# A change to a kernel

A Trainium2 kernel in Tile. Each change is traced through the code before it is run; then its result is given, and at the end why.

## The inputs

From the reference program:

~~~python
D_MODEL = 2048
BATCH = 1
SEQ = 256
DEPTH = 1
N_META = 16
D_MIX = 2 * D_MODEL
D_CONV = D_MIX // 2
CONV_GROUPS = 16
SHORT_CONV_W = 3
D_SSM = D_MIX - D_CONV
SSM_HEAD_DIM = 64
SSM_HEADS = D_SSM // SSM_HEAD_DIM
SSM_GROUPS = 8
SSM_HEADS_PER_GROUP = SSM_HEADS // SSM_GROUPS
SSM_STATE = 128
SSM_CONV_W = 4
CHUNK = 128
SSD_FRONT_PAD = CHUNK - N_META
D_XBC = D_SSM + 2 * SSM_GROUPS * SSM_STATE
D_IN_PROJ = 3 * D_CONV + D_SSM + D_XBC + SSM_HEADS
D_FF = 4 * D_MODEL
EPS = 1e-6
DT_MIN = 1e-3
DT_MAX = 1e-1
kernel_name = "hymba_shortconv_ssd_hybrid_layer"
_first_inputs = setup_inputs
_narrow_inputs = setup_inputs
~~~

The reference program's inputs, by name, type and shape:

~~~text
x: float32 [1, 256, 2048]
meta_tokens: float32 [16, 2048]
w_in: float32 [1, 2048, 12320]
short_conv_w: float32 [1, 3, 2048]
conv_norm_g: float32 [1, 2048]
ssm_conv_w: float32 [1, 4, 4096]
ssm_conv_b: float32 [1, 4096]
dt_bias: float32 [1, 32]
a_log: float32 [1, 32]
d_skip: float32 [1, 32]
ssm_norm_g: float32 [1, 2048]
w_out: float32 [1, 4096, 2048]
pre_mix_g: float32 [1, 2048]
post_mix_g: float32 [1, 2048]
pre_mlp_g: float32 [1, 2048]
post_mlp_g: float32 [1, 2048]
w_ff1: float32 [1, 2048, 8192]
w_ff2: float32 [1, 8192, 2048]
~~~

## The kernel

This version passes the check below.

~~~python
from contextlib import ExitStack
import numpy as np
import concourse.bass as bass
import concourse.tile as tile
from concourse import mybir
from concourse._compat import with_exitstack
F32 = mybir.dt.float32
F32R = mybir.dt.float32r
BF16 = mybir.dt.bfloat16
AF = mybir.ActivationFunctionType
ALU = mybir.AluOpType
AX = mybir.AxisListType
P = 128
D = 2048
SEQ = 256
META = 16
T = SEQ + META
KD = D // P
DFF = 4 * D
NFF = DFF // P
NCONV = 16
NGRP = 8
EPS = 1e-6
NFINE = 3
O_B, O_C, O_V, O_Z, O_X = 0, 2048, 4096, 6144, 8192
O_SB, O_SC, O_DT = 10240, 11264, 12288
V_G0, V_G2, V_GCN, V_GSN, V_SCW, V_CW, V_CB, V_DSK, V_DTB, V_AL = (
    0, 16, 32, 48, 64, 112, 240, 272, 288, 289)
NV = 290
C_ID, C_MASK, C_REP, C_SEL, C_M4, C_OZ, C_HOT, C_NS = (
    0, 128, 256, 384, 392, 396, 397, 403)
NCST = 787
def bc(ap, axis, shape):
    return ap.unsqueeze(axis).broadcast_to(shape)
@with_exitstack
def hymba_layer(ctx: ExitStack, tc: tile.TileContext, ht, x, meta, vec, cst, g1, g3,
                w_in, w_out, w_ff1, w_ff2, out):
    nc = tc.nc
    PSUM = bass.MemoryType.PSUM
    mm = nc.tensor.matmul
    tr = nc.tensor.transpose
    stt = nc.vector.scalar_tensor_tensor
    ts = nc.vector.tensor_scalar
    mul = nc.vector.tensor_mul
    act = nc.scalar.activation
    const = ctx.enter_context(tc.tile_pool(name="const", bufs=1))
    ring = ctx.enter_context(tc.tile_pool(name="ring", bufs=3))
    yctx = ctx.enter_context(ExitStack())
    nrm = yctx.enter_context(tc.tile_pool(name="nrm", bufs=1, side="right"))
    pm = ctx.enter_context(tc.tile_pool(name="pm", bufs=4, space=PSUM))
    pa = ctx.enter_context(tc.tile_pool(name="pa", bufs=3, space=PSUM))
    pn = ctx.enter_context(tc.tile_pool(name="pn", bufs=1, space=PSUM))
    def banks(i):
        if i % 2 == 0:
            return [pm.tile([P, 512], F32, tag="mm", name="mm") for _ in range(4)]
        return ([pa.tile([P, 512], F32, tag="aux", name="mm") for _ in range(3)]
                + [pn.tile([P, 512], F32, tag="n", name="mm")])
    def auxbank():
        return pa.tile([P, 512], F32, tag="aux", name="aux")
    def rsqrt(r, v, t):
        act(t, v, AF.Sqrt)
        nc.vector.reciprocal(r, t)
        stt(t, r, -0.5, v, op0=ALU.mult, op1=ALU.mult)
        mul(t, t, r)
        stt(r, t, 1.5, r, op0=ALU.add, op1=ALU.mult)
    aux, clock = [], [0]
    def later(delay, fn):
        aux.append((clock[0] + delay, fn))
    def chain(steps):
        if steps:
            (delay, fn), rest = steps[0], steps[1:]
            def run():
                fn()
                chain(rest)
            later(delay, run)
    def pump():
        clock[0] += 1
        due = [a for a in aux if a[0] <= clock[0]]
        if due:
            first = min(due, key=lambda a: a[0])
            aux.remove(first)
            first[1]()
    def drain():
        while aux:
            pump()
    def kp(w, k0, nk, c0, n):
        return w[k0 * P:(k0 + nk) * P, c0:c0 + n].rearrange("(k p) n -> p k n", p=P)
    groups = []
    for q in range(4):
        conv, ssm = [("c", q), ("v", q), ("b", q)], [("s", 2 * q), ("s", 2 * q + 1)]
        groups += [("z", q)] + (conv + ssm if q == 0 else ssm + conv)
    pieces = []
    for kind, i in groups:
        for j in range(4):
            if kind == "s":
                segs = [(0, O_X + 256 * i, 256), (256, O_SB + P * i, P), (384, O_SC + P * i, P)]
            else:
                base = {"z": O_Z, "c": O_C, "v": O_V, "b": O_B}[kind]
                segs = [(0, base + 512 * i, 512)]
            pieces.append((4, [(d, d + n, kp(w_in, 4 * j, 4, c, n)) for d, c, n in segs]))
    k_out = [2 * (8 * half + 2 * q + i) for q in range(4) for half in range(2) for i in range(2)]
    k_ff = list(range(0, NFF, 2))
    base_out = len(pieces)
    pieces += [(2, [(0, 1024, kp(w_out, k, 2, 1024 * h, 1024))]) for h in range(2) for k in k_out]
    base_ff1 = len(pieces)
    pieces += [(4, [(0, 512, kp(w_ff1, 4 * j, 4, 512 * n, 512))]) for n in range(16) for j in range(4)]
    base_ff2 = len(pieces)
    pieces += [(2, [(0, 1024, kp(w_ff2, k, 2, 1024 * h, 1024))]) for h in range(2) for k in k_ff]
    parts = {}
    def load(i):
        if i >= len(pieces) or i in parts:
            return
        nk, segs = pieces[i]
        raw, wh, wl = (
            ring.tile([P, 2048], d, tag=t, name=t, bufs=n).rearrange("p (k n) -> p k n", k=nk)
            for t, d, n in (("raw", F32, 3), ("wh", F32R, 3), ("wl", F32R, 2)))
        step = 1 if i < NFINE else nk
        for k in range(0, nk, step):
            ks = slice(k, k + step)
            for lo, hi, src in segs:
                nc.sync.dma_start(raw[:, ks, lo:hi], src[:, ks])
        step = nk // 4 or 1 if i < NFINE or any(b - 3 <= i < b + 4 for b in (base_ff1,)) else max(1, nk // 2)
        for k in range(0, nk, step):
            ks = slice(k, k + step)
            nc.scalar.copy(wh[:, ks], raw[:, ks])
            nc.vector.tensor_sub(wl[:, ks], raw[:, ks], wh[:, ks])
        parts[i] = (wh, wl)
    def piece(i):
        for d in range(3):
            load(i + d)
        return parts.pop(i) if i in parts else None
    vec_sb = const.tile([P, NV], F32, name="vec_sb")
    cst_sb = const.tile([P, NCST], F32, name="cst_sb")
    ident = cst_sb[:, C_ID:C_ID + P]
    ones = const.tile([P, P], F32, name="ones")
    nc.vector.memset(ones, 1.0)
    nsel = nrm.tile([P, 6, 64], F32R, name="nsel")
    hot = nrm.tile([P, 6, P], F32R, name="hot")
    rhl = nrm.tile([P, SEQ], F32R, name="rhl")
    def vcol(i):
        return vec_sb[:, i:i + 1]
    ybuf = yctx.enter_context(tc.tile_pool(name="ybuf", bufs=1, side="right"))
    yt = [ybuf.tile([P, 2, SEQ], F32, tag=f"y{i}", name=f"y{i}") for i in range(16)]
    def scratch(tag, dtype=F32):
        t = nrm.tile([P, 2, SEQ], dtype, tag=tag, name=tag)
        return t.rearrange("p a b -> p (a b)")
    quarters = {}
    def sumsq(q, y2, rows):
        sq, sqh, sql = scratch("sq"), scratch("sqh", F32R), scratch("sql", F32R)
        act(sq, y2.rearrange("p a b -> p (a b)"), AF.Square)
        nc.scalar.copy(sqh, sq)
        nc.vector.tensor_sub(sql, sq, sqh)
        def products():
            if q not in quarters:
                quarters[q] = [pn.tile([P, 512], F32, tag="n", name="nps"), 0]
            ps, n = quarters[q]
            for t in range(2):
                for s_ in (sqh, sql):
                    mm(ps[:64, :SEQ], lhsT=nsel[:, rows[t]], rhs=s_[:, t * SEQ:(t + 1) * SEQ],
                       start=(n == 0), stop=(n == 15))
                    n += 1
            quarters[q][1] = n
            if n == 16:
                norm_rows(q)
                chain([(6 if i == 0 else 1, lambda i=i: norm_apply(q, i)) for i in range(4)])
        later(3, products)
    def norm_rows(q):
        ps = quarters[q][0]
        v = scratch("nv")[:64, :SEQ]
        rt = scratch("nr")[:64]
        r, t = rt[:, :SEQ], rt[:, SEQ:]
        ts(v, ps[:64, :SEQ], EPS, None, op0=ALU.add)
        rsqrt(r, v, t)
        nc.vector.tensor_copy(rhl[:64], r)
        nc.vector.tensor_sub(rhl[32:64], r[32:64], rhl[32:64])
    def norm_apply(q, i):
        rb = auxbank()
        if i < 2:
            y2, gcol, slots = yt[2 * q + i], V_GCN + 4 * q + 2 * i, (2 * i, 2 * i + 1)
        else:
            y2, gcol, slots = yt[8 + 2 * q + i - 2], V_GSN + 4 * q + 2 * (i - 2), (2 + i,)
        for n, slot in enumerate(slots):
            mm(rb[:, n * SEQ:(n + 1) * SEQ], lhsT=hot[:, slot], rhs=rhl, start=True, stop=True)
        for t in range(2):
            n = t if i < 2 else 0
            stt(y2[:, t], y2[:, t], vcol(gcol + t), rb[:, n * SEQ:(n + 1) * SEQ],
                op0=ALU.mult, op1=ALU.mult)
    with ExitStack() as p1:
        xp = p1.enter_context(tc.tile_pool(name="xp", bufs=1, side="right"))
        sp = p1.enter_context(tc.tile_pool(name="sp", bufs=1))
        XH = [xp.tile([P, T], F32R, name=f"XH{k}") for k in range(KD)]
        XL = [xp.tile([P, T], F32R, name=f"XL{k}") for k in range(KD)]
        R0 = xp.tile([P, T], F32, name="R0")
        R0sq = xp.tile([P, T], F32, name="R0sq")
        dtt = xp.tile([P, 4, 32], F32, name="dtt")
        hlx = xp.tile([P, 2, P], F32, name="hlx")
        ah = xp.tile([P, 2, 4, P], F32R, name="ah")
        idb = xp.tile([P, P], BF16, name="idb")
        mkb = xp.tile([P, 4, P], BF16, name="mkb")
        xs0 = sp.tile([P, 2, T], F32, tag="xs", name="hs0", bufs=2)
        hs = [xs0[:, 0], xs0[:, 1]] + [yt[k].rearrange("p a b -> p (a b)")[:, :T] for k in range(2, KD)]
        nc.scalar.dma_start(vec_sb, vec)
        wdt = sp.tile([P, 2, 256], F32, tag="xd", name="wdt").rearrange("p a b -> p (a b)")
        for k in range(KD):
            nc.sync.dma_start(hs[k], ht[k * P:(k + 1) * P, :])
            if k % 4 == 0 and k < 12:
                load(k // 4)
        nc.scalar.dma_start(cst_sb, cst)
        nc.scalar.dma_start(wdt.rearrange("p (k n) -> p k n", k=KD), kp(w_in, 0, KD, O_DT, 32))
        rq = xp.tile([P, 3, 3], F32, name="rq")
        def split_input(k):
            act(XH[k], hs[k], AF.Copy, scale=vcol(V_G0 + k))
            stt(XL[k], hs[k], vcol(V_G0 + k), XH[k].bitcast(F32), op0=ALU.mult, op1=ALU.subtract)
        def norm_input(k):
            xg = sp.tile([P, T], F32, tag="acc", name="xg", bufs=3)
            stt(xg, hs[k], vcol(V_G0 + k), R0, op0=ALU.mult, op1=ALU.mult)
            nc.scalar.copy(XH[k], xg)
            nc.vector.tensor_sub(XL[k], xg, XH[k])
        def input_norms():
            v, r, t = rq[:, 0], rq[:, 1], rq[:, 2]
            nc.vector.memset(v, 0.0)
            for i, (src, n) in enumerate(((meta, META), (x[:P], P), (x[P:], P))):
                xn = ring.tile([P, 2048], F32, tag="raw", name="xn")[:n]
                nc.sync.dma_start(xn, src)
                act(xn, xn, AF.Square, accum_out=v[:n, i:i + 1])
            ts(v, v, 1.0 / D, EPS, op0=ALU.mult, op1=ALU.add)
            rsqrt(r, v, t)
            dg = sp.tile([P, T], F32, tag="th", name="dg", bufs=2)
            ps = auxbank()
            for i, (lo, n) in enumerate(((0, META), (META, P), (META + P, P))):
                ts(dg[:n, lo:lo + n], ident[:n, :n], r[:n, i:i + 1], None, op0=ALU.mult)
                mm(ps[:, lo:lo + n], lhsT=ones[:n], rhs=dg[:n, lo:lo + n], start=True, stop=True)
            nc.scalar.copy(R0, ps[:, :T])
            act(R0sq, R0, AF.Square)
        def small(tag, dtype=F32):
            if tag not in ("e", "d", "sts"):
                return scratch(tag, dtype)
            shape = [P, 2, 256] if tag == "sts" else [P, 4, P]
            t = sp.tile(shape, dtype, tag=tag, name="dt_" + tag, bufs=1 if tag == "sts" else 2)
            return t.rearrange("p a b -> p (a b)")
        dts = {}
        def dt_proj():
            wdh = small("sqh", F32R)
            wdl = small("sql", F32R)
            nc.scalar.copy(wdh, wdt)
            nc.vector.tensor_sub(wdl, wdt, wdh)
            dp = auxbank()
            for k in range(KD):
                ks = slice(32 * k, 32 * (k + 1))
                mm(dp[:32, :T], lhsT=wdh[:, ks], rhs=XH[k], start=(k == 0), stop=False)
                mm(dp[:32, :T], lhsT=wdh[:, ks], rhs=XL[k], start=False, stop=False)
                mm(dp[:32, :T], lhsT=wdl[:, ks], rhs=XH[k], start=False, stop=(k == KD - 1))
            dv = small("sts")[:32, :T]
            mul(dv, dp[:32, :T], R0[:32])
            ts(dv, dv, vec_sb[:32, V_DTB:V_DTB + 1], None, op0=ALU.add)
            dts["dv"] = dv
        def dt_softplus():
            dv = dts["dv"]
            da, ds_, dq, dpo, dt_ = (small(n)[:32, :T] for n in ("sq", "nv", "nr", "e", "d"))
            stt(da, dv, -1.0, dv, op0=ALU.mult, op1=ALU.max)
            act(da, da, AF.Exp, scale=-1.0)
            ts(dq, da, 2.0, None, op0=ALU.add)
            nc.vector.reciprocal(dq, dq)
            mul(ds_, da, dq)
            mul(dq, ds_, ds_)
            ts(dpo, dq, 1.0 / 15.0, None, op0=ALU.mult)
            for n in (13, 11, 9, 7, 5, 3):
                stt(dpo, dpo, 1.0 / n, dq, op0=ALU.add, op1=ALU.mult)
            stt(dpo, dpo, 1.0, ds_, op0=ALU.add, op1=ALU.mult)
            ts(dv, dv, 0.0, None, op0=ALU.max)
            stt(dt_, dpo, 2.0, dv, op0=ALU.mult, op1=ALU.add)
            dts["dt"] = dt_
        def dt_decay():
            dt_ = dts["dt"]
            one1 = small("nr")
            ad, acs = small("sq")[:32, :T], small("nv")
            nc.vector.memset(one1, 1.0)
            nc.vector.memset(acs, 0.0)
            an = sp.tile([32, 1], F32, tag="an", name="an")
            act(an, vec_sb[:32, V_AL:V_AL + 1], AF.Exp)
            ts(ad, dt_, an, -1.0, op0=ALU.mult, op1=ALU.mult)
            for a, b in ((0, META), (META, META + P), (META + P, T)):
                nc.vector.tensor_tensor_scan(acs[:32, a:b], one1[:32, :b - a], ad[:, a:b], 0.0,
                                             op0=ALU.mult, op1=ALU.add)
            dd = small("sts")[:32, :META + P]
            for a, b in ((0, META), (META, META + P)):
                act(dd[:, a:b], acs[:32, a:b], AF.Exp, bias=acs[:32, b - 1:b], scale=-1.0)
            mul(dd, dd, dt_[:, :META + P])
            tq = auxbank()
            tr(tq[:, 0:32], dt_[:, META:META + P], ident[:32, :32])
            tr(tq[:, 32:64], dt_[:, META + P:T], ident[:32, :32])
            tr(tq[:, 64:96], dd[:, META:META + P], ident[:32, :32])
            tr(tq[:META, 96:128], dd[:, :META], ident[:32, :32])
            nc.vector.tensor_copy(dtt[:, 0:3].rearrange("p a b -> p (a b)"), tq[:, 0:96])
            nc.vector.tensor_copy(dtt[:META, 3], tq[:META, 96:128])
            dts["acs"] = acs
        def dt_stack():
            acs = dts["acs"]
            rep = auxbank()
            mm(rep[:, :SEQ], lhsT=cst_sb[:, C_REP:C_REP + P], rhs=acs[:, META:T], start=True, stop=True)
            ahi, alo = small("sqh", F32R)[:, :SEQ], small("sq")[:, :SEQ]
            nc.vector.tensor_copy(ahi, rep[:, :SEQ])
            nc.vector.tensor_sub(alo, rep[:, :SEQ], ahi)
            ahf = ahi.bitcast(F32)
            m4 = cst_sb[:, C_M4:C_M4 + 4]
            nc.vector.memset(hlx[0:64], 1.0)
            for c in range(2):
                cs = slice(P * c, P * (c + 1))
                ts(hlx[64:96, c], ahf[64:96, cs], -1.0, None, op0=ALU.mult)
                ts(hlx[96:128, c], alo[96:128, cs], -1.0, None, op0=ALU.mult)
                for lo, hi, src in ((0, 32, ahf), (32, 64, alo)):
                    mul(ah[lo:hi, c], bc(src[lo:hi, cs], 1, [32, 4, P]),
                                         bc(m4[lo:hi], 2, [32, 4, P]))
                for lo, hi in ((64, 96), (96, 128)):
                    nc.vector.tensor_copy(ah[lo:hi, c], bc(m4[lo:hi], 2, [32, 4, P]))
        def dt_consts():
            nc.vector.tensor_copy(idb, ident)
            nc.vector.tensor_copy(mkb, bc(cst_sb[:, C_MASK:C_MASK + P], 1, [P, 4, P]))
            ts(vec_sb[:, V_CW:V_DSK], vec_sb[:, V_CW:V_DSK], 0.5, None, op0=ALU.mult)
            nc.vector.tensor_copy(nsel.rearrange("p i m -> p (i m)"), cst_sb[:, C_NS:C_NS + 384])
            for i in range(6):
                nc.vector.tensor_copy(hot[:, i], cst_sb[:, C_HOT + i:C_HOT + i + 1].broadcast_to([P, P]))
            nc.vector.memset(rhl.bitcast(F32), 0.0)
        pers = p1.enter_context(tc.tile_pool(name="pers", bufs=1))
        xem, bmt = [], []
        for i in range(2):
            a = pers.tile([P, 256], F32, name=f"xem{i}")
            b = pers.tile([P, P], F32, name=f"bmt{i}")
            nc.gpsimd.memset(a, 0.0)
            nc.gpsimd.memset(b, 0.0)
            xem.append(a)
            bmt.append(b)
        def conv4(ps, ft, width, off, dst):
            n = off + width
            raw = sp.tile([P, T], F32, tag="ev", name="ev", bufs=2)
            nc.scalar.copy(raw[:, :n], ps)
            acc = sp.tile([P, T], F32, tag="acc", name="acc", bufs=3)[:, :width]
            th = sp.tile([P, T], F32, tag="th", name="th", bufs=2)[:, :width]
            act(acc, raw[:, off:n], AF.Identity, scale=vcol(V_CW + 96 + ft), bias=vcol(V_CB + ft))
            for k in (2, 1, 0):
                s = 3 - k
                a0 = max(0, s - off)
                stt(acc[:, a0:], raw[:, off - s + a0:n - s], vcol(V_CW + 32 * k + ft), acc[:, a0:],
                    op0=ALU.mult, op1=ALU.add)
            act(th, acc, AF.Tanh)
            stt(dst, th, 1.0, acc, op0=ALU.add, op1=ALU.mult)
        sz = {}
        def heads(ap):
            return ap.rearrange("p (h d) -> p h d", h=4)
        def ssd(g, xs, bf, cf):
            xe, bm = xem[g % 2], bmt[g % 2]
            sel = cst_sb[:, C_SEL + g:C_SEL + g + 1]
            xd = sp.tile([P, 2, 256], F32, tag="xd", name="xd")
            xe1 = sp.tile([P, 256], F32, tag="xe1", name="xe1")
            b1 = sp.tile([P, P], F32, tag="b1", name="b1")
            cb = sp.tile([P, 2, P], F32, tag="cb", name="cb")
            sts = sp.tile([P, 2, 256], F32, tag="sts", name="sts")
            es, ds = [], []
            got = {}
            def dts_of(i, n):
                return bc(dtt[:n, i, 4 * g:4 * g + 4], 2, [n, 4, 64])
            def flip_x():
                t1 = auxbank()
                for c in range(2):
                    for t in range(2):
                        tr(t1[:, (2 * c + t) * P:(2 * c + t + 1) * P],
                           xs[:, t, META + P * c:META + P * (c + 1)], ident)
                for c in range(2):
                    mul(heads(xd[:, c]), heads(t1[:, c * 256:(c + 1) * 256]), dts_of(c, P))
                mul(heads(xe1), heads(t1[:, 0:256]), dts_of(2, P))
            def flip_b():
                t2 = auxbank()
                for t in range(2):
                    tr(t2[:META, t * P:(t + 1) * P], xs[:, t, :META], ident)
                tr(t2[:META, 256:384], bf[:, :META], ident)
                tr(t2[:, 384:512], bf[:, META:META + P], ident)
                mul(heads(xe[:META]), heads(t2[:META, 0:256]), dts_of(3, META))
                nc.scalar.copy(bm[:META], t2[:META, 256:384])
                nc.scalar.copy(b1, t2[:, 384:512])
            def c_times_b():
                cbp = auxbank()
                for c in range(2):
                    mm(cbp[:, c * P:(c + 1) * P], lhsT=bf[:, META + P * c:META + P * (c + 1)],
                       rhs=cf[:, P * c:P * (c + 1)], start=True, stop=True)
                nc.scalar.copy(cb.rearrange("p a b -> p (a b)"), cbp[:, :256])
                lz = sp.tile([P, P], F32R, tag="lz", name="lz")
                ts(lz, cst_sb[:, C_OZ:C_OZ + 1].broadcast_to([P, P]), sel, None, op0=ALU.mult)
                got["lz"] = lz
            def states():
                s_ = auxbank()
                mm(s_[:, 0:256], lhsT=bm, rhs=xe, start=True, stop=True)
                mm(s_[:, 256:512], lhsT=b1, rhs=xe1, start=True, stop=True)
                nc.scalar.copy(sts[:, 0], s_[:, 0:256])
                mul(heads(sts[:, 1]), heads(sts[:, 0]), got["last"].unsqueeze(2).broadcast_to([P, 4, 64]))
                nc.vector.tensor_add(sts[:, 1], sts[:, 1], s_[:, 256:512])
            def from_start(c):
                def run():
                    pe = auxbank()
                    mm(pe, lhsT=got["lz"], rhs=ah[:, c].rearrange("p r l -> p (r l)"), start=True, stop=True)
                    e = sp.tile([P, 4, P], F32, tag="e", name="e", bufs=2)
                    act(e.rearrange("p r l -> p (r l)"), pe, AF.Exp)
                    es.append(e)
                    lg = sp.tile([P, P], F32R, tag="lg", name="lg", bufs=2)
                    ts(lg, hlx[:, c], sel, None, op0=ALU.mult)
                    got["lg"] = lg
                    if c == 0:
                        got["last"] = sp.tile([P, 4], F32, tag="last", name="last")
                        nc.scalar.copy(got["last"], e[:, :, P - 1])
                    mul(e, e, bc(cf[:, P * c:P * (c + 1)], 1, [P, 4, P]))
                return run
            def within(c):
                def run():
                    pd = auxbank()
                    mm(pd, lhsT=idb, rhs=mkb.rearrange("p r l -> p (r l)"), start=True, stop=False)
                    mm(pd, lhsT=got["lg"], rhs=ah[:, c].rearrange("p r l -> p (r l)"), start=False, stop=True)
                    d_ = sp.tile([P, 4, P], F32, tag="d", name="d_", bufs=2)
                    act(d_.rearrange("p r l -> p (r l)"), pd, AF.Exp)
                    ds.append(d_)
                    mul(d_, d_, bc(cb[:, c], 1, [P, 4, P]))
                return run
            def outputs(c):
                def run():
                    if c == 0:
                        got["y"] = auxbank()
                    yp = got["y"]
                    for t in range(2):
                        cols = slice(t * 256 + c * P, t * 256 + (c + 1) * P)
                        for first in (True, False):
                            for j in range(2):
                                r = 2 * t + j
                                hsl = slice(r * 64, (r + 1) * 64)
                                mm(yp[64 * j:64 * (j + 1), cols],
                                   lhsT=xd[:, c, hsl] if first else sts[:, c, hsl],
                                   rhs=ds[c][:, r] if first else es[c][:, r],
                                   start=first, stop=not first)
                return run
            def gate():
                y2 = yt[8 + g]
                for t in range(2):
                    stt(y2[:, t], xs[:, t, META:], vcol(V_DSK + 2 * g + t),
                        got["y"][:, t * SEQ:(t + 1) * SEQ], op0=ALU.mult, op1=ALU.add)
                stt(y2, sz.pop(g), 0.5, y2, op0=ALU.mult, op1=ALU.mult)
            def norm():
                sumsq(g // 2, yt[8 + g], (4 + g % 2, 4 + g % 2))
            chain([(2, flip_x), (1, flip_b), (1, c_times_b), (1, from_start(0)), (1, within(0)),
                   (1, states), (1, from_start(1)), (1, within(1)), (2, outputs(0)), (1, outputs(1)),
                   (1, gate), (1, norm)])
        t_lo = {"z": META, "b": META, "c": META - 2, "v": META - 2}
        for gi, (kind, idx) in enumerate(groups):
            raw_x = gi < 4
            ps = banks(0 if gi != 1 else 1)
            if kind == "s":
                xs = sp.tile([P, 2, T], F32, tag="xs", name="xs", bufs=2)
                bf = sp.tile([P, T], F32, tag="bf", name="bf", bufs=2)
                cf = sp.tile([P, SEQ], F32, tag="cf", name="cf", bufs=2)
            elif kind == "z":
                for g in (2 * idx, 2 * idx + 1):
                    sz[g] = sp.tile([P, 2, SEQ], F32, tag="sz", name="sz", bufs=2)
            elif kind == "c":
                cs_t = sp.tile([P, 4, SEQ + 2], F32, tag="cs", name="cs_t")
            for j in range(4):
                wh, wl = piece(4 * gi + j)
                if gi == 0:
                    for k in range(4 * j, 4 * j + 4):
                        split_input(k)
                    if j == 2:
                        input_norms()
                elif gi == 4:
                    for k in range(4 * j, 4 * j + 4):
                        norm_input(k)
                for f in range(4):
                    fs = slice(f * P, (f + 1) * P)
                    if kind == "s":
                        lo = 0 if f < 3 else META - 4
                    else:
                        lo = t_lo[kind]
                    n = T - lo
                    o = ps[f][:, :n]
                    for k in range(4):
                        kk = 4 * j + k
                        mm(o, lhsT=wh[:, k, fs], rhs=XH[kk][:, lo:], start=(kk == 0), stop=False)
                        mm(o, lhsT=wh[:, k, fs], rhs=XL[kk][:, lo:], start=False, stop=False)
                        mm(o, lhsT=wl[:, k, fs], rhs=XH[kk][:, lo:], start=False, stop=(kk == KD - 1))
                    if j < 3:
                        pump()
                        continue
                    if kind == "s":
                        if f < 2:
                            conv4(o, 2 * idx + f, T, 0, xs[:, f])
                        elif f == 2:
                            conv4(o, 16 + idx, T, 0, bf)
                        else:
                            conv4(o, 24 + idx, SEQ, 4, cf)
                    elif kind == "z":
                        if raw_x:
                            zr = sp.tile([P, T], F32, tag="acc", name="zr", bufs=3)[:, :SEQ]
                            mul(zr, o, R0[:, META:])
                            o = zr
                        th = sp.tile([P, T], F32, tag="th", name="th", bufs=2)
                        act(th[:, :SEQ], o, AF.Tanh, scale=0.5)
                        stt(sz[2 * idx + f // 2][:, f % 2], th[:, :SEQ], 1.0, o, op0=ALU.add, op1=ALU.mult)
                    elif kind == "c":
                        if raw_x:
                            mul(cs_t[:, f], o, R0sq[:, META - 2:])
                        else:
                            nc.scalar.copy(cs_t[:, f], o)
                    elif kind == "v":
                        ft = 4 * idx + f
                        q = sp.tile([P, SEQ + 2], F32, tag="q", name="q")
                        mul(q, cs_t[:, f], o)
                        yy = yt[2 * idx + f // 2][:, f % 2]
                        act(yy, q[:, 2:], AF.Copy, scale=vcol(V_SCW + 32 + ft))
                        stt(yy, q[:, 1:SEQ + 1], vcol(V_SCW + 16 + ft), yy, op0=ALU.mult, op1=ALU.add)
                        stt(yy, q[:, 0:SEQ], vcol(V_SCW + ft), yy, op0=ALU.mult, op1=ALU.add)
                    else:
                        yy = yt[2 * idx + f // 2][:, f % 2]
                        mul(yy, yy, o)
                        if raw_x:
                            mul(yy, yy, R0[:, META:])
                        if f % 2:
                            later(1, lambda q=idx, i=f // 2: sumsq(q, yt[2 * q + i], (2 * i, 2 * i + 1)))
                    pump()
            if gi == 1:
                chain([(1, dt_proj), (2, dt_softplus), (2, dt_decay), (4, dt_stack), (1, dt_consts)])
            if kind == "s":
                ssd(idx, xs, bf, cf)
    jit = ctx.enter_context(tc.tile_pool(name="jit", bufs=3))
    left = ctx.enter_context(tc.tile_pool(name="left", bufs=1))
    def tok_stationary(base, korder, src, parity, dst, gain, ssq, done):
        npc = len(korder)
        split = {}
        def prep(i):
            load(base + i)
            if i >= 2 * npc or i in split:
                return
            yh = jit.tile([P, 2, SEQ], F32R, tag="jh", name="jh")
            yl = jit.tile([P, 2, SEQ], F32R, tag="jl", name="jl")
            s = src[korder[i % npc] // 2]
            nc.scalar.copy(yh, s)
            nc.vector.tensor_sub(yl, s, yh)
            split[i] = (yh, yl)
        for h in range(2):
            four = banks(parity + h)
            ps = [four[:2], four[2:]]
            for step in [[i] for i in range(npc - 2)] + [[npc - 2, npc - 1]]:
                for i in step:
                    for d in range(3):
                        prep(npc * h + i + d)
                for blk in range(2):
                    bs = slice(blk * P, (blk + 1) * P)
                    for nb in range(2):
                        ns = slice(512 * nb, 512 * (nb + 1))
                        o = ps[blk][nb]
                        for i in step:
                            wh, wl = parts[base + npc * h + i]
                            yh, yl = split[npc * h + i]
                            for k in range(2):
                                first = i == 0 and k == 0
                                last = i == npc - 1 and k == 1
                                mm(o, lhsT=yh[:, k, bs], rhs=wh[:, k, ns], start=first, stop=False)
                                mm(o, lhsT=yh[:, k, bs], rhs=wl[:, k, ns], start=False, stop=False)
                                mm(o, lhsT=yl[:, k, bs], rhs=wh[:, k, ns], start=False, stop=last)
                        pump()
                        if step[-1] == npc - 1:
                            ns = slice(1024 * h + 512 * nb, 1024 * h + 512 * (nb + 1))
                            square_sum(o, ssq[:, blk, 2 * h + nb:2 * h + nb + 1])
                            mul(dst[:, blk, ns], o, gain[:, ns])
                    if h == 1 and step[-1] == npc - 1:
                        done(blk)
    def square_sum(ap, total):
        junk = left.tile([P, 512], F32, tag="junk", name="junk", bufs=2)
        act(junk, ap, AF.Square, accum_out=total)
    def rstd(dst, sums):
        nc.vector.reduce_sum(rv[:, 0:1], sums, axis=AX.X)
        ts(rv[:, 0:1], rv[:, 0:1], 1.0 / D, EPS, op0=ALU.mult, op1=ALU.add)
        rsqrt(dst, rv[:, 0:1], rv[:, 1:2])
    hres = left.tile([P, 2, D], F32, name="hres")
    ssq = left.tile([P, 3, 2, 4], F32, name="ssq")
    rr = left.tile([P, 3, 2], F32, name="rr")
    rv = left.tile([P, 2], F32, name="rv")
    R2 = left.tile([P, SEQ], F32, name="R2")
    dg2 = left.tile([P, 2, P], F32, name="dg2")
    xpool = ExitStack()
    xr = xpool.enter_context(tc.tile_pool(name="xr", bufs=1))
    xt = xr.tile([P, 2, D], F32, name="xt")
    gt = xr.tile([P, D], F32, name="g1t")
    nc.scalar.dma_start(gt, g1.partition_broadcast(P).rearrange("p a b -> p (a b)"))
    for blk in range(2):
        nc.scalar.dma_start(xt[:, blk], x[blk * P:(blk + 1) * P, :])
    def residual(blk):
        r = rr[:, 0, blk:blk + 1]
        rstd(r, ssq[:, 0, blk])
        for nb in range(4):
            ns = slice(512 * nb, 512 * (nb + 1))
            stt(hres[:, blk, ns], hres[:, blk, ns], r, xt[:, blk, ns], op0=ALU.mult, op1=ALU.add)
    tok_stationary(base_out, k_out, yt, 0, hres, gt, ssq[:, 0], residual)
    drain()
    xpool.close()
    yctx.close()
    h2pool = ExitStack()
    h2p = h2pool.enter_context(tc.tile_pool(name="h2p", bufs=1))
    hbp = ctx.enter_context(tc.tile_pool(name="hbp", bufs=1, side="right"))
    hb = [hbp.tile([P, 2, SEQ], F32, tag=f"h{i}", name=f"h{i}") for i in range(NFF // 2)]
    H2 = [[h2p.tile([P, SEQ], F32R, tag=f"h2{a}{k}", name=f"h2{a}{k}") for a in "hl"] for k in range(KD)]
    for blk in range(2):
        bs = slice(blk * P, (blk + 1) * P)
        tps = [pm.tile([P, 512], F32, tag="mm", name="tp") for _ in range(4)]
        for k in range(KD):
            tp = tps[k % 4][:, (k // 4) * P:(k // 4 + 1) * P]
            tr(tp, hres[:, blk, k * P:(k + 1) * P], ident)
            act(H2[k][0][:, bs], tp, AF.Copy, scale=vcol(V_G2 + k))
            stt(H2[k][1][:, bs], tp, vcol(V_G2 + k), H2[k][0][:, bs].bitcast(F32),
                op0=ALU.mult, op1=ALU.subtract)
    def second_norm():
        for blk in range(2):
            for nb in range(4):
                square_sum(hres[:, blk, 512 * nb:512 * (nb + 1)], ssq[:, 1, blk, nb:nb + 1])
            rstd(rr[:, 1, blk:blk + 1], ssq[:, 1, blk])
            ts(dg2[:, blk], ident, rr[:, 1, blk:blk + 1], None, op0=ALU.mult)
        def spread():
            r2p = pm.tile([P, 512], F32, tag="mm", name="r2p")
            for blk in range(2):
                mm(r2p[:, blk * P:(blk + 1) * P], lhsT=ones, rhs=dg2[:, blk], start=True, stop=True)
            nc.scalar.copy(R2, r2p[:, :SEQ])
        later(3, spread)
    tpool = h2pool.enter_context(tc.tile_pool(name="tpool", bufs=3))
    for n in range(16):
        ps = banks(n + 1)
        for j in range(4):
            wh, wl = piece(base_ff1 + 4 * n + j)
            for f in range(4):
                fs = slice(f * P, (f + 1) * P)
                o = ps[f][:, :SEQ]
                for k in range(4):
                    kk = 4 * j + k
                    hh, hl = H2[kk]
                    mm(o, lhsT=wh[:, k, fs], rhs=hh, start=(kk == 0), stop=False)
                    mm(o, lhsT=wh[:, k, fs], rhs=hl, start=False, stop=False)
                    mm(o, lhsT=wl[:, k, fs], rhs=hh, start=False, stop=(kk == KD - 1))
                pump()
                if j == 3:
                    ft = 4 * n + f
                    t_ = tpool.tile([P, SEQ], F32, tag="t", name="t_")
                    stt(t_, o, 0.0, R2, op0=ALU.max, op1=ALU.mult)
                    act(hb[ft // 2][:, ft % 2], t_, AF.Square)
            if n == 0 and j == 0:
                second_norm()
    h2pool.close()
    fr = ctx.enter_context(tc.tile_pool(name="fr", bufs=1))
    fg = fr.tile([P, 2, D], F32, name="fg")
    g3t = fr.tile([P, D], F32, name="g3t")
    nc.scalar.dma_start(g3t, g3.partition_broadcast(P).rearrange("p a b -> p (a b)"))
    def result(blk):
        r = rr[:, 2, blk:blk + 1]
        rstd(r, ssq[:, 2, blk])
        for nb in range(4):
            ns = slice(512 * nb, 512 * (nb + 1))
            stt(fg[:, blk, ns], fg[:, blk, ns], r, hres[:, blk, ns], op0=ALU.mult, op1=ALU.add)
            nc.sync.dma_start(out[blk * P:(blk + 1) * P, ns], fg[:, blk, ns])
    tok_stationary(base_ff2, k_ff, hb, 1, fg, g3t, ssq[:, 2], result)
def _constants():
    c = np.zeros((P, NCST), np.float32)
    p = np.arange(P)
    c[p, C_ID + p] = 1.0
    c[:, C_MASK:C_MASK + P] = np.where(p[None, :] >= p[:, None], 0.0, -1e30)
    c[p % 32, C_REP + p] = 1.0
    for g in range(NGRP):
        c[:, C_SEL + g] = (p % 32) // 4 == g
    for r in range(4):
        c[:, C_M4 + r] = (p % 32) % 4 == r
    c[:, C_OZ] = p < 64
    for i in range(6):
        c[:, C_HOT + i] = (p % 32 == i) & (p < 64)
        for m in (i, 32 + i):
            c[:, C_NS + 64 * i + m] = 1.0 / 128 if i < 4 else 1.0 / 256
    return c
def kernel(**inputs):
    import concourse.bacc as bacc
    from concourse.bass_utils import run_bass_kernel_spmd
    a = {k: np.asarray(v) for k, v in inputs.items()}
    def cols(v):
        return np.asarray(v).reshape(-1, P).T
    vec = np.concatenate([
        cols(a["pre_mix_g"][0]), cols(a["pre_mlp_g"][0]), cols(a["conv_norm_g"][0]),
        cols(a["ssm_norm_g"][0]),
        *[cols(a["short_conv_w"][0, k]) for k in range(3)],
        *[cols(a["ssm_conv_w"][0, k]) for k in range(4)],
        cols(a["ssm_conv_b"][0]),
        cols(np.repeat(a["d_skip"][0], 64)),
        np.tile(a["dt_bias"][0], 4)[:, None], np.tile(a["a_log"][0], 4)[:, None],
    ], axis=1)
    arrays = {
        "ht": np.ascontiguousarray(np.concatenate([a["meta_tokens"], a["x"][0]], axis=0).T),
        "x": np.ascontiguousarray(a["x"][0]),
        "meta": np.ascontiguousarray(a["meta_tokens"]),
        "vec": np.ascontiguousarray(vec),
        "cst": _constants(),
        "g1": np.ascontiguousarray(a["post_mix_g"]),
        "g3": np.ascontiguousarray(a["post_mlp_g"]),
        "w_in": np.ascontiguousarray(a["w_in"][0]),
        "w_out": np.ascontiguousarray(a["w_out"][0]),
        "w_ff1": np.ascontiguousarray(a["w_ff1"][0]),
        "w_ff2": np.ascontiguousarray(a["w_ff2"][0]),
    }
    nc = bacc.Bacc("TRN2", target_bir_lowering=False, num_devices=1)
    args = [nc.dram_tensor(n, v.shape, F32, kind="ExternalInput").ap() for n, v in arrays.items()]
    args.append(nc.dram_tensor("out", (SEQ, D), F32, kind="ExternalOutput").ap())
    with tile.TileContext(nc) as tc:
        hymba_layer(tc, *args)
    r = run_bass_kernel_spmd(nc, [arrays], core_ids=[0])
    return r.results[0]["out"].reshape(1, SEQ, D)
~~~

## The check

Each version is built for the chip and then run in the instruction-level simulator with its race detector on. The run must end, and the outputs must be finite and agree with the reference within bounds. A version can fail by a data race, a semaphore race, a deadlock, NaN or inf, wrong values, a read of memory that it has not written, or a refusal by the build. The simulator fills memory that was never written with NaN and refuses most reads of bytes that still belong to an earlier tile. Tile gives a tile its slot at its first write; tiles of one tag take their slots in the order in which the code first writes them, while other ready work may be reordered; a deadlock over slots is found when the kernel is built. The race detector takes semaphore waits and drains, with what follows from them, as order. Queue order serves between TensorE's matmuls and transposes, except in the row-tile case below; on another engine it does not order a compute instruction's write after an earlier compute instruction's read, whatever the distance. It also counts as data races, when nothing orders them, two engines on one PSUM bank and 32-partition quadrant, reads included; two matmuls from different row tiles of one tiling mode into one bank and quadrant; and two Pool instructions in which different Q7 cores both read or both write the same 16 partitions, the cores being counted from each operand's start partition. A wait on an engine's compute instruction covers its earlier compute instructions. Most reads of SBUF or PSUM bytes last written under another tensor's name are refused, padding included.

## Change 1, to the kernel above

~~~diff
--- before.py
+++ after.py
@@ -21,7 +21,6 @@
 NCONV = 16
 NGRP = 8
 EPS = 1e-6
-NFINE = 3
 O_B, O_C, O_V, O_Z, O_X = 0, 2048, 4096, 6144, 8192
 O_SB, O_SC, O_DT = 10240, 11264, 12288
 V_G0, V_G2, V_GCN, V_GSN, V_SCW, V_CW, V_CB, V_DSK, V_DTB, V_AL = (
@@ -107,28 +106,30 @@
     base_ff2 = len(pieces)
     pieces += [(2, [(0, 1024, kp(w_ff2, k, 2, 1024 * h, 1024))]) for h in range(2) for k in k_ff]
     parts = {}
+    def fetch(i):
+        nk = pieces[i][0]
+        return [ring.tile([P, 2048], d, tag=t, name=t, bufs=n).rearrange("p (k n) -> p k n", k=nk)
+                for t, d, n in (("raw", F32, 3), ("wh", F32R, 3), ("wl", F32R, 2))]
+    def rows_in(i, raw, ks):
+        for lo, hi, src in pieces[i][1]:
+            nc.sync.dma_start(raw[:, ks, lo:hi], src[:, ks])
+    def halve(raw, wh, wl, ks):
+        nc.scalar.copy(wh[:, ks], raw[:, ks])
+        nc.vector.tensor_sub(wl[:, ks], raw[:, ks], wh[:, ks])
     def load(i):
         if i >= len(pieces) or i in parts:
             return
-        nk, segs = pieces[i]
-        raw, wh, wl = (
-            ring.tile([P, 2048], d, tag=t, name=t, bufs=n).rearrange("p (k n) -> p k n", k=nk)
-            for t, d, n in (("raw", F32, 3), ("wh", F32R, 3), ("wl", F32R, 2)))
-        step = 1 if i < NFINE else nk
+        nk = pieces[i][0]
+        raw, wh, wl = fetch(i)
+        rows_in(i, raw, slice(0, nk))
+        step = 1 if base_ff1 - 3 <= i < base_ff1 + 4 else nk // 2
         for k in range(0, nk, step):
-            ks = slice(k, k + step)
-            for lo, hi, src in segs:
-                nc.sync.dma_start(raw[:, ks, lo:hi], src[:, ks])
-        step = nk // 4 or 1 if i < NFINE or any(b - 3 <= i < b + 4 for b in (base_ff1,)) else max(1, nk // 2)
-        for k in range(0, nk, step):
-            ks = slice(k, k + step)
-            nc.scalar.copy(wh[:, ks], raw[:, ks])
-            nc.vector.tensor_sub(wl[:, ks], raw[:, ks], wh[:, ks])
+            halve(raw, wh, wl, slice(k, k + step))
         parts[i] = (wh, wl)
     def piece(i):
         for d in range(3):
             load(i + d)
-        return parts.pop(i) if i in parts else None
+        return parts[i]
     vec_sb = const.tile([P, NV], F32, name="vec_sb")
     cst_sb = const.tile([P, NCST], F32, name="cst_sb")
     ident = cst_sb[:, C_ID:C_ID + P]
@@ -162,8 +163,8 @@
             quarters[q][1] = n
             if n == 16:
                 norm_rows(q)
-                chain([(6 if i == 0 else 1, lambda i=i: norm_apply(q, i)) for i in range(4)])
-        later(3, products)
+                chain([(8 if i == 0 else 1, lambda i=i: norm_apply(q, i)) for i in range(4)])
+        later(5, products)
     def norm_rows(q):
         ps = quarters[q][0]
         v = scratch("nv")[:64, :SEQ]
@@ -199,18 +200,24 @@
         mkb = xp.tile([P, 4, P], BF16, name="mkb")
         xs0 = sp.tile([P, 2, T], F32, tag="xs", name="hs0", bufs=2)
         hs = [xs0[:, 0], xs0[:, 1]] + [yt[k].rearrange("p a b -> p (a b)")[:, :T] for k in range(2, KD)]
-        nc.scalar.dma_start(vec_sb, vec)
         wdt = sp.tile([P, 2, 256], F32, tag="xd", name="wdt").rearrange("p a b -> p (a b)")
-        for k in range(KD):
-            nc.sync.dma_start(hs[k], ht[k * P:(k + 1) * P, :])
-            if k % 4 == 0 and k < 12:
-                load(k // 4)
-        nc.scalar.dma_start(cst_sb, cst)
-        nc.scalar.dma_start(wdt.rearrange("p (k n) -> p k n", k=KD), kp(w_in, 0, KD, O_DT, 32))
+        warm = xp.tile([P, 1], F32, name="warm")
+        act(warm, ones[:, 0:1], AF.Square)
+        nc.sync.dma_start(vec_sb, vec)
+        nc.gpsimd.dma_start(cst_sb, cst)
+        nc.gpsimd.dma_start(wdt.rearrange("p (k n) -> p k n", k=KD), kp(w_in, 0, KD, O_DT, 32))
         rq = xp.tile([P, 3, 3], F32, name="rq")
         def split_input(k):
+            if k % 4 == 0:
+                first.append(fetch(k // 4))
+                parts[k // 4] = first[-1][1:]
+            one = slice(k % 4, k % 4 + 1)
+            nc.sync.dma_start(hs[k], ht[k * P:(k + 1) * P, :])
+            rows_in(k // 4, first[-1][0], one)
+            halve(*first[-1], one)
             act(XH[k], hs[k], AF.Copy, scale=vcol(V_G0 + k))
             stt(XL[k], hs[k], vcol(V_G0 + k), XH[k].bitcast(F32), op0=ALU.mult, op1=ALU.subtract)
+        first = []
         def norm_input(k):
             xg = sp.tile([P, T], F32, tag="acc", name="xg", bufs=3)
             stt(xg, hs[k], vcol(V_G0 + k), R0, op0=ALU.mult, op1=ALU.mult)
@@ -286,6 +293,9 @@
             for a, b in ((0, META), (META, META + P)):
                 act(dd[:, a:b], acs[:32, a:b], AF.Exp, bias=acs[:32, b - 1:b], scale=-1.0)
             mul(dd, dd, dt_[:, :META + P])
+            dts.update(acs=acs, dd=dd)
+        def dt_flip():
+            dt_, dd = dts["dt"], dts["dd"]
             tq = auxbank()
             tr(tq[:, 0:32], dt_[:, META:META + P], ident[:32, :32])
             tr(tq[:, 32:64], dt_[:, META + P:T], ident[:32, :32])
@@ -293,7 +303,6 @@
             tr(tq[:META, 96:128], dd[:, :META], ident[:32, :32])
             nc.vector.tensor_copy(dtt[:, 0:3].rearrange("p a b -> p (a b)"), tq[:, 0:96])
             nc.vector.tensor_copy(dtt[:META, 3], tq[:META, 96:128])
-            dts["acs"] = acs
         def dt_stack():
             acs = dts["acs"]
             rep = auxbank()
@@ -345,6 +354,15 @@
             act(th, acc, AF.Tanh)
             stt(dst, th, 1.0, acc, op0=ALU.add, op1=ALU.mult)
         sz = {}
+        def silu2(dst, z):
+            th = sp.tile([P, T], F32, tag="th", name="th", bufs=2)
+            act(th[:, :SEQ], z, AF.Tanh, scale=0.5)
+            stt(dst, th[:, :SEQ], 1.0, z, op0=ALU.add, op1=ALU.mult)
+        def first_gates():
+            for g in range(2):
+                for t in range(2):
+                    mul(sz[g][:, t], sz[g][:, t], R0[:, META:])
+                    silu2(sz[g][:, t], sz[g][:, t])
         def heads(ap):
             return ap.rearrange("p (h d) -> p h d", h=4)
         def ssd(g, xs, bf, cf):
@@ -442,13 +460,18 @@
                 stt(y2, sz.pop(g), 0.5, y2, op0=ALU.mult, op1=ALU.mult)
             def norm():
                 sumsq(g // 2, yt[8 + g], (4 + g % 2, 4 + g % 2))
-            chain([(2, flip_x), (1, flip_b), (1, c_times_b), (1, from_start(0)), (1, within(0)),
+            chain([(5, flip_x), (1, flip_b), (1, c_times_b), (1, from_start(0)), (1, within(0)),
                    (1, states), (1, from_start(1)), (1, within(1)), (2, outputs(0)), (1, outputs(1)),
                    (1, gate), (1, norm)])
+        def product(o, wh, wl, k, f, kk, lo):
+            fs = slice(f * P, (f + 1) * P)
+            mm(o, lhsT=wh[:, k, fs], rhs=XH[kk][:, lo:], start=(kk == 0), stop=False)
+            mm(o, lhsT=wh[:, k, fs], rhs=XL[kk][:, lo:], start=False, stop=False)
+            mm(o, lhsT=wl[:, k, fs], rhs=XH[kk][:, lo:], start=False, stop=(kk == KD - 1))
         t_lo = {"z": META, "b": META, "c": META - 2, "v": META - 2}
         for gi, (kind, idx) in enumerate(groups):
             raw_x = gi < 4
-            ps = banks(0 if gi != 1 else 1)
+            ps = banks(0)
             if kind == "s":
                 xs = sp.tile([P, 2, T], F32, tag="xs", name="xs", bufs=2)
                 bf = sp.tile([P, T], F32, tag="bf", name="bf", bufs=2)
@@ -459,28 +482,30 @@
             elif kind == "c":
                 cs_t = sp.tile([P, 4, SEQ + 2], F32, tag="cs", name="cs_t")
             for j in range(4):
-                wh, wl = piece(4 * gi + j)
                 if gi == 0:
-                    for k in range(4 * j, 4 * j + 4):
+                    for k in range(4 * (j + (j > 0)), min(4 * j + 8, KD)):
                         split_input(k)
-                    if j == 2:
-                        input_norms()
-                elif gi == 4:
+                if gi > 0 or j == 3:
+                    for d in range(3):
+                        load(4 * gi + j + d)
+                if gi == 1 and j == 1:
+                    input_norms()
+                wh, wl = parts[4 * gi + j]
+                if gi == 4:
                     for k in range(4 * j, 4 * j + 4):
                         norm_input(k)
+                if gi == 0:
+                    for k in range(4):
+                        for f in range(4):
+                            product(ps[f][:, :SEQ], wh, wl, k, f, 4 * j + k, META)
                 for f in range(4):
-                    fs = slice(f * P, (f + 1) * P)
                     if kind == "s":
                         lo = 0 if f < 3 else META - 4
                     else:
                         lo = t_lo[kind]
-                    n = T - lo
-                    o = ps[f][:, :n]
-                    for k in range(4):
-                        kk = 4 * j + k
-                        mm(o, lhsT=wh[:, k, fs], rhs=XH[kk][:, lo:], start=(kk == 0), stop=False)
-                        mm(o, lhsT=wh[:, k, fs], rhs=XL[kk][:, lo:], start=False, stop=False)
-                        mm(o, lhsT=wl[:, k, fs], rhs=XH[kk][:, lo:], start=False, stop=(kk == KD - 1))
+                    o = ps[f][:, :T - lo]
+                    for k in range(4 if gi else 0):
+                        product(o, wh, wl, k, f, 4 * j + k, lo)
                     if j < 3:
                         pump()
                         continue
@@ -492,21 +517,18 @@
                         else:
                             conv4(o, 24 + idx, SEQ, 4, cf)
                     elif kind == "z":
+                        z = sz[2 * idx + f // 2][:, f % 2]
                         if raw_x:
-                            zr = sp.tile([P, T], F32, tag="acc", name="zr", bufs=3)[:, :SEQ]
-                            mul(zr, o, R0[:, META:])
-                            o = zr
-                        th = sp.tile([P, T], F32, tag="th", name="th", bufs=2)
-                        act(th[:, :SEQ], o, AF.Tanh, scale=0.5)
-                        stt(sz[2 * idx + f // 2][:, f % 2], th[:, :SEQ], 1.0, o, op0=ALU.add, op1=ALU.mult)
+                            nc.scalar.copy(z, o)
+                        else:
+                            silu2(z, o)
                     elif kind == "c":
+                        nc.scalar.copy(cs_t[:, f], o)
                         if raw_x:
-                            mul(cs_t[:, f], o, R0sq[:, META - 2:])
-                        else:
-                            nc.scalar.copy(cs_t[:, f], o)
+                            mul(cs_t[:, f], cs_t[:, f], R0sq[:, META - 2:])
                     elif kind == "v":
                         ft = 4 * idx + f
-                        q = sp.tile([P, SEQ + 2], F32, tag="q", name="q")
+                        q = sp.tile([P, T], F32, tag="ev", name="q", bufs=2)[:, :SEQ + 2]
                         mul(q, cs_t[:, f], o)
                         yy = yt[2 * idx + f // 2][:, f % 2]
                         act(yy, q[:, 2:], AF.Copy, scale=vcol(V_SCW + 32 + ft))
@@ -521,7 +543,7 @@
                             later(1, lambda q=idx, i=f // 2: sumsq(q, yt[2 * q + i], (2 * i, 2 * i + 1)))
                     pump()
             if gi == 1:
-                chain([(1, dt_proj), (2, dt_softplus), (2, dt_decay), (4, dt_stack), (1, dt_consts)])
+                chain([(1, first_gates), (1, dt_proj), (2, dt_softplus), (1, dt_decay), (6, dt_stack), (1, dt_flip), (1, dt_consts)])
             if kind == "s":
                 ssd(idx, xs, bf, cf)
     jit = ctx.enter_context(tc.tile_pool(name="jit", bufs=3))
~~~

### Trace

1. The diff, hunk by hunk.
 - `NFINE` is deleted. `load` is split into `fetch`, `rows_in` and `halve` over the ring tags raw (3), wh (3) and wl (2). `piece` no longer pops.
 - The norm delays change: `later(5, products)`, and 8 before the first `norm_apply`.
 - A `warm` tile is added. `vec_sb` loads on sync, `cst_sb` and `wdt` on gpsimd. `split_input` now also loads `hs[k]` and one quarter of a weight piece.
 - `dt_decay` is cut into `dt_decay` and `dt_flip`.
 - `silu2` and `first_gates` are new. The ssd chain starts after 5 pumps instead of 2.
 - `product` is factored out. Every group of phase one takes `banks(0)`. Group 0 runs k outside f. `input_norms` moves to gi=1, j=1.
 - Group z copies raw into `sz`. Group c copies, then multiplies in SBUF. `q` moves to tag ev.
 - The dt chain gets new delays and members.

2. Names. `NFINE` has no use left in the new `load`. `first = []` stands after the def of `split_input` but before the group loop that calls it. `fetch` returns a list of three, `halve(*first[-1], one)` takes them as raw, wh, wl, and `first[-1][1:]` unpacks into two. `piece` is still called in ff1 and returns `parts[i]`, filled by its own `load(i)`. Step `nk // 2` is 2 or 1, never 0. These close.

3. Group 0 ring slots. j=0 runs k=0..7, so pieces 0 and 1 are fetched and each k fills quarter k%4 of raw, wh and wl. j=1 runs k=8..11: piece 2 takes wl of piece 0, whose products were emitted at j=0. j=2 runs k=12..15: piece 3 takes wl of piece 1, read at j=1. j=3 gives `range(16, 16)`, empty; then load(3) returns at once, load(4) takes wl of piece 2, and load(5) takes wl of piece 3, whose readers follow in code. Those readers need nothing from piece 5. All four quarters of every piece are written before its products, and XH/XL 4j..4j+3 exist at each j. No slot cycle.

4. Does not popping hold slots? `tok_stationary` already indexed `parts` without a pop while the ring kept turning, and a release depends on accessors rather than on Python references. Closed.

5. `hs` sources. `xs0` and `yt[2..15]` are first written by the DMA inside `split_input(k)`, before `act(XH[k], hs[k]...)`. Group v at gi=2 writes yt[0] and yt[1] only, which no `hs` uses. yt[8] is written by a gate long after gi=4, where `norm_input` last reads `hs`. Closed.

6. `input_norms` at gi=1, j=1. Three xn tiles follow raw 5, 6 and 7. At worst the last takes raw 7's slot, freed after wl 7 is written, which waits for the products of piece 5 coded just after. Those products read wl 5 and XH, not R0, so there is no loop. R0's first readers are the c evacuation (R0sq, j=3 of gi=1), `first_gates` and `dt_proj`, all later. `cst_sb` arrives by a Pool DMA and is first read here; Tile puts in the wait. The `wdt` load has 128*16=2048 short runs, against rings of 16 partitions of 16 KiB at 16 B per descriptor, 16384 each. Closed.

7. `warm` reads `ones[:, 0:1]`, memset earlier, and nobody reads `warm`. Space: tag q (258*4=1032 B) goes and one small column comes, so phase one shrinks.

8. Clock. Each group pumps 16 times, so gi=1 ends at 32. `first_gates` runs at 33, dt_proj 34, dt_softplus 36, dt_decay 37, dt_stack 43, dt_flip 44, dt_consts 45. `first_gates` works in place on sz[0] and sz[1], fully written at gi=0; the elementwise in-place operands coincide exactly. The raw z is multiplied by R0 once, then given z*(1+tanh(z/2)), as before. conv4 first runs at gi=4, after the 0.5 scaling in dt_consts.

9. dt buffers. `dt_flip` reads dt_ (tag d, slot 1 of 2) and dd (tag sts, bufs=1). dt_stack, between, takes sqh, sq and an aux bank only. The next sts and d tiles belong to ssd(0), after 80. acs (nv) is read at 43; nv's next writer is `norm_rows`. `dtt` is read from 85 on. Closed.

10. Widths. Group c copies 258 columns and multiplies by `R0sq[:, 14:]`, also 258. `q` is `[:, :258]` of an ev tile of 272 and every byte read is written. PSUM writers and readers keep their engines. pm banks for gi=1 wait only on ScalarE copies of group 0, which need no R0.

11. sumsq. Conv sumsq of q=0 runs at 62 and 64, products at 67 and 69. The second `sqh` is coded before the first products read the first. That products call needs nsel (45) and the pn bank, now unused by `banks(0)`, and only PE work, so it frees the slot. Order of starts: n==0 in the first products, n==16 in the fourth. pn holds one quarter at a time: q=0 closes near 119, q=1 opens near 150.

12. sz slots, bufs=2. ssd(0) chains from 80: flip_x 85, gate 96, norm 97. z at gi=6 writes sz[2] before pump 109 and sz[3] before pump 111. ssd(1) chains from 96: flip_x 101; products of norm(0), due 102, is older in the list and goes first, so flip_b is 103, outputs(0) 111, outputs(1) 112, gate 113. Can sz[3], which needs sz[1]'s slot, be written? Its `stt` on VectorE is coded before gate(1), the reader that frees sz[1]. Previously the gate came at 109, ahead of it.

13. Following that. gate(1) needs `xs`, `got["y"]`, sz[1] and yt[9]. The y bank needs outputs, whose VectorE inputs are coded by 109. The waiting silu2 pair holds two th slots and pm banks 2 and 3; nothing in ssd(1) takes th or pm. The gate is therefore ready work without a dependency on the blocked write, and Tile may place other ready work before a write that lacks a slot. PE is not stuck either: outputs(1) at 112 precedes gi=7's matmuls. No cycle, provided VectorE work passes the waiting write, which the slot rule permits.

14. Other ssd tags. Both chains have the same length and start 16 pumps apart, so bufs=1 tags xd, sts, cb turn over in order. xs of s2 is first written near 124, after gate(0) at 96; s3 near 140, after gate(1) at 113.

15. Tail. gi=23 ends at 384. Conv products of q=3 are due 387 and 389, the latter calling `norm_rows`; norm_apply runs at 397..400. `k_out` puts q=3 at indices 12..15, and prep(12) happens at step 10, after 40 pumps, clock 424. `banks(1)` at h=1 starts at 444, after nps is finished. The later delays still precede every read of yt.

16. Weighing. No uninitialised read, bank conflict or late norm was found. The riskiest access is the first write of sz[3] before gate(1) frees sz[1]; it closes because `stt(y2, sz.pop(g), ...)` depends on nothing behind that write. The forecast is a pass, with a build-time slot deadlock there as the remaining risk.

Verdict before the run: it passes the check (chance of passing: 77 in 100).

### Result

The version passed the check.

## Why change 1 passed

A near version deadlocked:

~~~text
DeadlockException: Deadlock detected!
Tile lz_2180 (needed by I-2181, InstTensorScalarPtr from kernel.py::394) is waiting for a slot of tag 'lz' (without tag= or offset=, a tile's tag is its name) of pool 'sp' (bufs=1); all of that tag's slots are held by lz_1817.
Tile aux_573 (needed by I-575, InstMatmult from kernel.py::239) is waiting for a slot of tag 'aux' (without tag= or offset=, a tile's tag is its name) of pool 'pa' (bufs=3); all of that tag's slots are held by mm_487, mm_488, mm_489.
[cut]
~~~

From that version to this one (the hunks that bear on the fault; 6 others are left out):

~~~diff
--- before.py
+++ after.py
@@ -353,4 +355,13 @@
             stt(dst, th, 1.0, acc, op0=ALU.add, op1=ALU.mult)
         sz = {}
+        def silu2(dst, z):
+            th = sp.tile([P, T], F32, tag="th", name="th", bufs=2)
+            act(th[:, :SEQ], z, AF.Tanh, scale=0.5)
+            stt(dst, th[:, :SEQ], 1.0, z, op0=ALU.add, op1=ALU.mult)
+        def first_gates():
+            for g in range(2):
+                for t in range(2):
+                    mul(sz[g][:, t], sz[g][:, t], R0[:, META:])
+                    silu2(sz[g][:, t], sz[g][:, t])
         def heads(ap):
             return ap.rearrange("p (h d) -> p h d", h=4)
@@ -461,5 +472,5 @@
         for gi, (kind, idx) in enumerate(groups):
             raw_x = gi < 4
-            ps = banks(0 if gi != 1 else 1)
+            ps = banks(0)
             if kind == "s":
                 xs = sp.tile([P, 2, T], F32, tag="xs", name="xs", bufs=2)
@@ -510,19 +518,16 @@
                             conv4(o, 24 + idx, SEQ, 4, cf)
                     elif kind == "z":
+                        z = sz[2 * idx + f // 2][:, f % 2]
                         if raw_x:
-                            zr = sp.tile([P, T], F32, tag="acc", name="zr", bufs=3)[:, :SEQ]
-                            mul(zr, o, R0[:, META:])
-                            o = zr
-                        th = sp.tile([P, T], F32, tag="th", name="th", bufs=2)
-                        act(th[:, :SEQ], o, AF.Tanh, scale=0.5)
-                        stt(sz[2 * idx + f // 2][:, f % 2], th[:, :SEQ], 1.0, o, op0=ALU.add, op1=ALU.mult)
+                            nc.scalar.copy(z, o)
+                        else:
+                            silu2(z, o)
                     elif kind == "c":
+                        nc.scalar.copy(cs_t[:, f], o)
                         if raw_x:
-                            mul(cs_t[:, f], o, R0sq[:, META - 2:])
-                        else:
-                            nc.scalar.copy(cs_t[:, f], o)
+                            mul(cs_t[:, f], cs_t[:, f], R0sq[:, META - 2:])
                     elif kind == "v":
                         ft = 4 * idx + f
-                        q = sp.tile([P, SEQ + 2], F32, tag="q", name="q")
+                        q = sp.tile([P, T], F32, tag="ev", name="q", bufs=2)[:, :SEQ + 2]
                         mul(q, cs_t[:, f], o)
                         yy = yt[2 * idx + f // 2][:, f % 2]
@@ -539,5 +544,5 @@
                     pump()
             if gi == 1:
-                chain([(1, dt_proj), (2, dt_softplus), (2, dt_decay), (4, dt_stack), (1, dt_consts)])
+                chain([(1, first_gates), (1, dt_proj), (2, dt_softplus), (1, dt_decay), (6, dt_stack), (1, dt_flip), (1, dt_consts)])
             if kind == "s":
                 ssd(idx, xs, bf, cf)
~~~

The riskiest place is the R0 dependency in groups 0 and 1. `input_norms()` now runs at gi=1, j=1, needs `ps = auxbank()` and ends with R0 and R0sq.

In the near version `banks(0 if gi != 1 else 1)` had given group 1 all three `pa` slots. Those banks are released by `mul(cs_t[:, f], o, R0sq[:, META - 2:])`, which needs R0sq, which needs an aux bank. The message prints the wait that closes this cycle: aux_573 waits, and mm_487, mm_488 and mm_489 hold the slots. In pool `pa` only the odd case of `banks` makes tiles named mm, and in phase one only group 1 took it, so they are group 1's banks. That lz_2180 is a downstream waiter is likely; the message does not say so.

`ps = banks(0)` leaves `pa` free for `input_norms`. Alone it would leave another fault: group 0's `pm` banks are released by `mul(zr, o, R0[:, META:])`, and that read of R0 is coded before R0's first write (not run). `nc.scalar.copy(z, o)` releases them without R0, and `first_gates` scales later. The copy before the R0sq multiply frees the c banks early too.

The deciding rule, from the task's slot rule, is that tiles of one tag get slots in code order of first writes. The kernel before the change also used `banks(1)` at gi=1, but called `input_norms` at gi=0, j=2, before those banks were written.

On a chip. No chip run of this version is shown, and a pass in the simulator leaves that open.

The trace in hindsight. The forecast was right. Step 10 decided half of it: "pm banks for gi=1 wait only on ScalarE copies of group 0, which need no R0". The other half is missing. Step 6 tests `input_norms` for ring slots only and never counts the aux bank it takes against `pa`; step 11 notes only that `pn` is free.

Step 6 is false in "R0's first readers are the c evacuation": the first reader is `act(R0sq, R0, AF.Square)`, and the c evacuation reads R0sq. Step 10 is false in "PSUM writers and readers keep their engines": the raw z and raw c banks were read by VectorE multiplies and are now read by ScalarE copies, which is harmless here because Tile orders two engines on one bank. The other numbers recount correctly, among them clocks 33 to 45, 85, 96, 103, 111 to 113, 397 to 400, 424 and 444.

The pass settles the doubt of steps 12 and 13: sz[3]'s write, coded before gate(1) at 113, makes no slot cycle. Step 16 ranked that place above the R0 cycle.

To carry over. When a statistic is computed later than before, check that every PSUM bank its own matmuls need can be released without it, including the banks held by groups whose evacuation multiplies by it.
